# A change to a kernel

A Trainium2 kernel in Tile. Each change is traced through the code before it is run; then its result is given, and at the end why.

## The inputs

From the reference program:

~~~python
D_MODEL = 1024
BATCH = 1
SEQ = 1024
DEPTH = 2
N_MIXERS = 2
N_GLA = (DEPTH + 1) // 2
N_DIFF = DEPTH // 2
GLA_HEADS = 4
GLA_DK = D_MODEL // 2
GLA_DV = D_MODEL
GLA_HK = GLA_DK // GLA_HEADS
GLA_HV = GLA_DV // GLA_HEADS
GLA_GATE_RANK = 16
GLA_TAU = 16.0
GLA_CHUNK = 64
DIFF_HEADS = 8
DIFF_HEAD_DIM = D_MODEL // (2 * DIFF_HEADS)
Q_BLOCK = 128
D_FF = -(-8 * D_MODEL // (3 * 256)) * 256
NORM_EPS = 1e-6
SUBLN_EPS = 1e-5
kernel_name = "hybrid_gla_diffattn_swiglu"
_drawn_inputs = setup_inputs
def setup_inputs(seed: int = 0) -> dict:
    key = jax.random.key(seed)
    ks = jax.random.split(key, 20)
    D = D_MODEL
    def w(k, shape, fan_in):
        return jax.random.normal(k, shape, jnp.float32) * fan_in ** -0.5
    def gain(k, shape):
        return 1.0 + 0.02 * jax.random.normal(k, shape, jnp.float32)
    gla_in_w = 2 * GLA_DK + 2 * GLA_DV
    return {
        "x": jax.random.normal(ks[0], (BATCH, SEQ, D), jnp.float32),
        "gla_w_in": w(ks[1], (N_GLA, D, gla_in_w), D),
        "gla_w_gate_a": w(ks[2], (N_GLA, D, GLA_GATE_RANK), D),
        "gla_w_gate_b": w(ks[3], (N_GLA, GLA_GATE_RANK, GLA_DK), GLA_GATE_RANK),
        "gla_b_gate": 0.1 * jax.random.normal(ks[4], (N_GLA, GLA_DK), jnp.float32),
        "gla_norm": gain(ks[5], (N_GLA, GLA_HV)),
        "gla_w_out": w(ks[6], (N_GLA, GLA_DV, D), GLA_DV),
        "diff_w_in": w(ks[7], (N_DIFF, D, 3 * D), D),
        "diff_lam_q1": 0.1 * jax.random.normal(ks[8], (N_DIFF, DIFF_HEAD_DIM), jnp.float32),
        "diff_lam_k1": 0.1 * jax.random.normal(ks[9], (N_DIFF, DIFF_HEAD_DIM), jnp.float32),
        "diff_lam_q2": 0.1 * jax.random.normal(ks[10], (N_DIFF, DIFF_HEAD_DIM), jnp.float32),
        "diff_lam_k2": 0.1 * jax.random.normal(ks[11], (N_DIFF, DIFF_HEAD_DIM), jnp.float32),
        "diff_norm": gain(ks[12], (N_DIFF, 2 * DIFF_HEAD_DIM)),
        "diff_w_out": w(ks[13], (N_DIFF, D, D), D),
        "norm_mixer": gain(ks[14], (DEPTH, D)),
        "norm_ffn": gain(ks[15], (DEPTH, D)),
        "ffn_w_in": w(ks[16], (DEPTH, D, 2 * D_FF), D),
        "ffn_w_out": w(ks[17], (DEPTH, D_FF, D), D_FF),
        "norm_final": gain(ks[18], (D,)),
    }
def setup_inputs(seed=0):
    import zlib
    import numpy as np
    out = dict(_drawn_inputs(seed))
    spreads = {}
    factors = {'gla_norm': 3.797,
     'diff_lam_k1': 8.0,
     'diff_lam_q2': 8.0,
     'diff_norm': 6.419,
     'norm_ffn': 2.761,
     'norm_final': 2.902}
    for name, (base, spread) in spreads.items():
        noise = np.random.default_rng([zlib.crc32(name.encode()), seed]).standard_normal(out[name].shape)
        drawn = base * np.exp(spread * noise) if base else spread * noise
        out[name] = __import__('jax').numpy.asarray(drawn.astype(out[name].dtype))
    for name, factor in factors.items():
        out[name] = (out[name] * factor).astype(out[name].dtype)
    return out
~~~

## The kernel

This version passes the check below. Parts that the changes do not touch are left out, as marked.

~~~python
import math
from contextlib import ExitStack
import concourse.bass as bass
import concourse.tile as tile
from concourse import mybir
from concourse._compat import with_exitstack
F32 = mybir.dt.float32
F32R = mybir.dt.float32r
BF16 = mybir.dt.bfloat16
U8 = mybir.dt.uint8
AF = mybir.ActivationFunctionType
ALU = mybir.AluOpType
AX = mybir.AxisListType
P = 128
S = 1024
D = 1024
KD = D // P
NH = 2
HT = S // NH
# ... lines 20 to 25 left out
NG = 5
# ... lines 27 to 29 left out
def merge(main, filler):
    if not main:
        return list(filler)
    out, done = [], 0
    n, k = len(main), len(filler)
    for i, f in enumerate(main):
        out.append(f)
        upto = (i + 1) * k // n
        out.extend(filler[done:upto])
        done = upto
    return out
def emit(steps):
    for f in steps:
        f()
@with_exitstack
def trunk_kernel(ctx: ExitStack, tc: tile.TileContext, xT, gin, gv, ga, gb, gout,
# ... lines 46 to 49 left out
    xpool = ctx.enter_context(tc.tile_pool(name="xpool", bufs=1))
    hpool = ctx.enter_context(tc.tile_pool(name="hpool", bufs=1))
    tmp = ctx.enter_context(tc.tile_pool(name="tmp", bufs=2))
# ... lines 53 to 62 left out
    xt = [[xpool.tile([P, HT], F32, name=f"x{k}_{s}") for s in range(NH)] for k in range(KD)]
    def load_x(s, ks=range(KD)):
        for k in ks:
            nc.sync.dma_start(out=xt[k][s], in_=xT[k * P:(k + 1) * P, s * HT:(s + 1) * HT])
# ... lines 67 to 78 left out
    def lam_consts():
        lamb = tmp.tile([P, HT], F32, name="sq", bufs=2)[:, :256].rearrange("p (a b) -> p a b", a=4)
        nc.scalar.dma_start(out=lamb, in_=lamv.partition_broadcast(P))
        pr = tmp.tile([P, HT], F32, name="sq", bufs=2)[:, :128].rearrange("p (a b) -> p a b", a=2)
        for i in range(2):
            nc.vector.tensor_tensor(out=pr[:, i, :], in0=lamb[:, 2 * i, :], in1=lamb[:, 2 * i + 1, :], op=ALU.mult)
        nc.vector.reduce_sum(out=dots, in_=pr, axis=AX.X)
        nc.scalar.activation(out=dots, in_=dots, func=AF.Exp)
        nc.vector.tensor_tensor(out=neglam, in0=dots[:, 1:2], in1=dots[:, 0:1], op=ALU.subtract)
        nc.vector.tensor_scalar(out=neglam, in0=neglam, scalar1=-LAMBDA_INIT, scalar2=None, op0=ALU.add)
        nc.vector.tensor_scalar(out=gdiff, in0=vec[:, 42:43], scalar1=1.0 - LAMBDA_INIT, scalar2=None,
                                op0=ALU.mult)
    wpool = ctx.enter_context(tc.tile_pool(name="wpool", bufs=1))
    dram = ctx.enter_context(tc.tile_pool(name="dram", bufs=1, space=bass.MemoryType.DRAM))
    PS = {}
    def psum(pc, *pools):
        for name, bufs in pools:
            PS[name] = pc.enter_context(tc.tile_pool(name=name, bufs=bufs, space=bass.MemoryType.PSUM,
                                                     reuse_waits="tile"))
    def bank(name="A"):
        return PS[name].tile([P, HT], F32, name=f"ps{name}")
    turn = {"i": 3}
    def raw_w():
        return wpool.tile([P, 1024], F32, name="wraw", bufs=2)
    def w_set(i):
        return [wpool.tile([P, 1024], F32R, name=f"w{i}{c}") for c in "hl"]
    def load_w(src, sub=nc.vector.tensor_tensor):
        raw = raw_w()
        hi, lo = w_set(turn["i"])
        turn["i"] = (turn["i"] + 1) % NW
        nc.sync.dma_start(out=raw, in_=src)
        nc.scalar.copy(out=hi, in_=raw)
        tmp_last["w"] = sub(out=lo, in0=raw, in1=hi.bitcast(F32), op=ALU.subtract).ins
        return hi, lo
    def split(hi, lo, src):
        ins = nc.scalar.copy(out=hi, in_=src)
        nc.vector.tensor_tensor(out=lo, in0=src, in1=hi.bitcast(F32), op=ALU.subtract)
        return ins
    def mm3(ps, ahi, alo, bhi, blo, start, stop):
        mm(ps, ahi, bhi, start=start, stop=False)
        mm(ps, ahi, blo, start=False, stop=False)
        mm(ps, alo, bhi, start=False, stop=stop)
    tmp_last = {}
    def exp_ln_table():
        return tc.keep_in_program_order(nc.scalar.preload_act_table_set("natural_log_exp_and_others"))
    def scratch(name):
        return tmp.tile([P, HT], F32, name=name, bufs=2 if name == "sq" else 1)
    def rstd_of(sqsum, n, eps, pool, rs=None, t=None, c=slice(0, HT), parts=False):
        ps = bank(pool)[:, c]
        sqsum = sqsum[:, c]
        if parts:
            hi = tmp.tile([P, HT], F32R, name="sq", bufs=2)[:, c]
            lo = tmp.tile([P, HT], F32R, name="rs", bufs=1)[:, c]
            nc.scalar.copy(out=hi, in_=sqsum)
            nc.vector.tensor_tensor(out=lo, in0=sqsum, in1=hi.bitcast(F32), op=ALU.subtract)
            mm(ps, onesr, hi, start=True, stop=False)
            mm(ps, onesr, lo, start=False, stop=True)
# ... lines 136 to 138 left out
        rstd_chain(ps, rs, (t or scratch("sq"))[:, c], n, eps)
        return rs
    def rstd_chain(ps, rs, t, n, eps):
        nc.scalar.activation(out=rs, in_=ps, func=AF.Ln, scale=1.0 / n, bias=eps6 if eps == 1e-6 else eps5)
        tmp_last["rs"] = nc.scalar.activation(out=rs, in_=rs, func=AF.Exp, scale=-0.5).ins
        nc.vector.scalar_tensor_tensor(out=t, in0=ps, scalar=n * eps, in1=rs, op0=ALU.add, op1=ALU.mult)
        nc.vector.scalar_tensor_tensor(out=t, in0=t, scalar=-0.5 / n, in1=rs, op0=ALU.mult, op1=ALU.mult)
        nc.vector.scalar_tensor_tensor(out=rs, in0=t, scalar=1.5, in1=rs, op0=ALU.add, op1=ALU.mult)
    def squares(s, ks, acc=None, c=slice(0, HT)):
        for k in ks:
            sq = scratch("sq") if acc else scratch("sqacc")
            nc.scalar.activation(out=sq[:, c], in_=xt[k][s][:, c], func=AF.Square)
            if acc:
                tmp_last["sq"] = nc.vector.tensor_tensor(out=acc[:, c], in0=acc[:, c], in1=sq[:, c], op=ALU.add).ins
            acc = acc or sq
        return acc
    def rms_stats(s, rs=None):
        return rstd_of(squares(s, range(KD)), D, 1e-6, "A", rs)
    hh = [[None] * NH for _ in range(KD)]
    hl = [[None] * NH for _ in range(KD)]
    def norm_h(gcol, s):
        rs = rms_stats(s)
        for k in range(KD):
            t = tmp.tile([P, HT], F32, name="sq", bufs=2)
            nc.vector.scalar_tensor_tensor(out=t, in0=xt[k][s], scalar=vec[:, gcol + k:gcol + k + 1],
                                           in1=rs, op0=ALU.mult, op1=ALU.mult)
            hh[k][s] = hpool.tile([P, HT], F32R, name=f"hh{k}_{s}")
            hl[k][s] = hpool.tile([P, HT], F32R, name=f"hl{k}_{s}")
            split(hh[k][s], hl[k][s], t)
    def h_of(s):
        return [hh[k][s] for k in range(KD)], [hl[k][s] for k in range(KD)]
    def proj_half(w, s, ps, ks=range(KD)):
        hi, lo = w
        for k in ks:
            mm3(ps, hi[:, k * P:(k + 1) * P], lo[:, k * P:(k + 1) * P], hh[k][s], hl[k][s],
                k == 0, k == KD - 1)
    def out_half(wts, acts, s, m, ps=None):
        ps = bank() if ps is None else ps
        n = len(wts)
        for i, ((hi, lo), (ah, al)) in enumerate(zip(wts, acts)):
            mm3(ps, hi[:, m * P:(m + 1) * P], lo[:, m * P:(m + 1) * P], ah, al, i == 0, i == n - 1)
        nc.vector.tensor_tensor(out=xt[m][s], in0=xt[m][s], in1=ps, op=ALU.add)
    def first_weights(layer, s):
        w = []
        for i in range(2):
            raw = raw_w()
            nc.sync.dma_start(out=raw, in_=fin[layer, i * DFT])
            blk = []
            for j in range(2):
                hi, lo = [hpool.tile([P, HT], F32R, name=f"h{c}{2 * i + j}_{s}") for c in "hl"]
                split(hi, lo, raw[:, j * HT:(j + 1) * HT])
                blk += [(hi[:, o:o + P], lo[:, o:o + P]) for o in range(0, HT, P)]
            w.append(blk)
        return {"g": w[0], "u": w[1]}
    pcA = ExitStack()
    psum(pcA, ("A", 3), ("B", 5))
    with ExitStack() as pc:
        gp = pc.enter_context(tc.tile_pool(name="gp", bufs=1))
        spare = {"s": None, "i": 0}
        def work():
# ... lines 199 to 203 left out
            return hpool.tile([P, HT], F32, name="u", tag=f"h{'hl'[i % 2]}{i // 2}_{spare['s']}")
# ... lines 205 to 210 left out
        def load_gate():
            hi, lo = load_w(ga)
            v = lambda t: t.rearrange("p (k c) -> p k c", c=P)[:, :, 16:32]
            nc.vector.tensor_copy(out=v(hi), in_=v(lo))
            return hi
        def gate1_steps(w, s, ps):
            def one(k):
                for h in (hh[k][s], hl[k][s]):
                    mm(ps, w[:, k * P:(k + 1) * P], h, start=k == 0 and h is hh[k][s],
                       stop=k == KD - 1 and h is hl[k][s])
            return [lambda k=k: one(k) for k in range(KD)]
        scale = {}
        def first_tokens(k):
            x, g = xt[k][0], vec[:, k:k + 1]
            hh[k][0], hl[k][0] = [hpool.tile([P, HT], F32R, name=f"h{c}{k}_0") for c in "hl"]
            nc.scalar.mul(hh[k][0], x, g)
            nc.vector.scalar_tensor_tensor(out=hl[k][0], in0=x, scalar=g, in1=hh[k][0].bitcast(F32), op0=ALU.mult,
                                           op1=ALU.subtract)
            scale["acc"] = squares(0, [k], scale.get("acc"))
        def first_scale():
            acc = scale["acc"]
            ps = bank("B")[:, :CPH]
            for t in range(CPH):
                mm(ps[:, t:t + 1], acc[:, t * P:(t + 1) * P], ones[:, :1], start=True, stop=True)
            scale["row"] = rstd_of(acc, D, 1e-6, "B", hpool.tile([P, HT], F32, name="hl7_1"))
            scale["col"], t = [gp.tile([P, CPH], F32, name=f"scale{i}") for i in range(2)]
            rstd_chain(ps, scale["col"], t, D, 1e-6)
        def scaled(out, ps, s, f=None):
# ... lines 239 to 244 left out
            elif f is None:
# ... lines 246 to 252 left out
        def gate1(s):
            ps = bank()
            emit(gate1_steps(load_gate(), s, ps))
# ... lines 256 to 282 left out
        def norm_late():
            with tc.issue_after(tl["done", GH - 2].ins):
                norm_h(0, 1)
        def norm_early():
            with tc.issue_after(tl["done", NU - 2].ins):
                norm_h(16, 0)
        def qkv_steps(u):
            s, h = divmod(u, GH)
            steps = []
            def qk(which, idx):
                w = load_w(gin[idx])
                ps = bank()
                proj_half(w, s, ps)
                qk_out(which, u, ps)
            def vstep(t, c):
                if t == 0:
                    c["w"] = [load_w(gv[h, i]) for i in range(2)]
                if t % 2 == 0:
                    c["ps"] = bank()
# ... lines 302 to 304 left out
                for k in range(KD):
                    hi, lo = c["w"][k // 4]
                    j = (k % 4) * 256
                    mm3(ps, hh[k][s][:, o:o + P], hl[k][s][:, o:o + P], hi[:, j:j + 256], lo[:, j:j + 256],
                        k == 0, k == KD - 1)
# ... lines 310 to 326 left out
        def r_steps(u):
            s, h = divmod(u, GH)
            def rstep(vt):
                w = load_w(gin[8 + 2 * h + vt])
                ps = bank()
# ... lines 332 to 336 left out
        def unit_steps(u):
# ... lines 338 to 341 left out
            def gate():
                zp = bank("B")
# ... lines 344 to 351 left out
                nc.vector.scalar_tensor_tensor(out=gk, in0=zp, scalar=0.0, in1=e, op0=ALU.min, op1=ALU.subtract)
                bp = bank("B")
# ... lines 354 to 358 left out
            def level(m):
# ... lines 360 to 369 left out
                ps = bank("B")
                nc.vector.tensor_tensor(out=L1, in0=bv[:, :, 1, :], in1=mid, op=ALU.subtract)
                if m > 1:
                    nc.vector.tensor_tensor(out=L0, in0=mid, in1=bv[:, :, 0, :], op=ALU.subtract)
# ... lines 374 to 382 left out
                for t in range(CPH):
                    ns = slice(t * nb, (t + 1) * nb)
# ... lines 385 to 396 left out
            def diag():
                q, k = tl["q", u], tl["k", u]
                ps = bank("B")
                for t in range(CPH):
                    sl = slice(t * P, (t + 1) * P)
                    mm(ps[:, sl], k[:, sl], q[:, sl], start=True, stop=True)
                nc.vector.copy_predicated(out=at, mask=masks[0], data=ps)
            def kdec():
# ... lines 405 to 408 left out
                nc.vector.tensor_tensor(out=kd.rearrange("p (c t) -> p c t", t=P),
                                        in0=b3[:, :, P - 1:P].broadcast_to([P, CPH, P]), in1=b3, op=ALU.subtract)
                nc.scalar.activation(out=kd, in_=kd, func=AF.Exp)
                nc.vector.tensor_tensor(out=kd, in0=kd, in1=k, op=ALU.mult)
                tp = bank("B")
# ... lines 414 to 424 left out
            def state():
                kdT, last = c["kdT"], c["last"]
                for t in range(c["n"]):
                    if t % 2 == 0:
                        kv = bank("B")
# ... lines 430 to 438 left out
                    else:
                        nc.vector.scalar_tensor_tensor(out=st, in0=tl["s", h, cc], scalar=last[:, t:t + 1],
                                                       in1=kvp, op0=ALU.mult, op1=ALU.add)
                    tl["s", h, cc + 1] = st
            def outp(vt):
                ps = bank("B")
                vs = slice(vt * P, (vt + 1) * P)
                for t in range(CPH):
                    cc = s * CPH + t
                    sl = slice(t * P, (t + 1) * P)
# ... lines 449 to 454 left out
            def norm():
                for vt in range(2):
                    nc.scalar.activation(out=tl["r", u, vt], in_=tl["r", u, vt], func=AF.Silu)
                with tc.issue_after(exp_ln_table().ins):
                    norm2()
            def norm2():
                acc = tmp.tile([P, HT], F32, name="sqacc", bufs=1)
                sq = tmp.tile([P, HT], F32, name="sq", bufs=2)
                nc.scalar.activation(out=acc, in_=c["o", 0], func=AF.Square)
                nc.scalar.activation(out=sq, in_=c["o", 1], func=AF.Square)
                nc.vector.tensor_tensor(out=acc, in0=acc, in1=sq, op=ALU.add)
                rs = rstd_of(acc, 256, 1e-6, "B")
                for vt in range(2):
# ... lines 468 to 473 left out
                    tl["done", u] = split(oh, ol, o)
# ... lines 475 to 488 left out
        def out_steps(*us):
# ... lines 490 to 496 left out
            return [lambda m=m: one(m) for m in range(KD)]
        nc.scalar.preload_act_table_set("natural_log_exp_and_others")
        w0 = [load_gate()]
        for k in range(KD):
# ... lines 501 to 504 left out
        tmp_last["w0"] = tmp_last["w"]
        pss = [bank("A"), bank("B"), bank("B")]
        gate = gate1_steps(w0[0], 0, pss[0])
        for i, k in [(0, 0), (0, 1), (0, 2), (1, 0), (1, 1), (0, 3), (1, 2), (1, 3), (0, 4), (2, 0), (1, 4), (2, 1),
# ... lines 509 to 512 left out
            elif i == 0:
# ... lines 514 to 519 left out
        emit(qkv_steps(0))
        with tc.issue_after(tmp_last["w0"]):
# ... lines 522 to 528 left out
        for u in range(NU):
# ... lines 530 to 533 left out
            elif 0 < u < NU - 2:
# ... lines 535 to 537 left out
            spare["s"] = {0: 1, 1: 1, 2: 1, 4: 0, 5: 0, 6: 0}.get(u)
# ... lines 539 to 545 left out
            emit(merge(st, fill))
            if u == NU - 1:
                first0 = first_weights(0, 1)
        emit(out_steps(NU - 1))
    def swiglu(layer, gcol, first_w, last, first=0):
        a, b = first, 1 - first
        KH = KD // 2
        JS = range(KH)
        ND = 2
        tt = nc.vector.tensor_tensor
        with ExitStack() as pc:
            fp = pc.enter_context(tc.tile_pool(name=f"fp{layer}", bufs=1, reuse_waits="tile"))
            acts, W, st, B, c = {}, {0: first_w}, {}, {}, {}
            def ftile(name, shape=HT, dt=F32, bufs=1):
                return fp.tile([P, shape], dt, name=name, bufs=bufs)
            def blocks(hi, lo, n, o=0):
                return [(hi[:, o + j * P:o + (j + 1) * P], lo[:, o + j * P:o + (j + 1) * P]) for j in range(n)]
            def load_raw(i):
                raw = raw_w()
                nc.sync.dma_start(out=raw, in_=fin[layer, i])
                return raw
            def silu_tile():
                return wpool.tile([P, 1024], F32, name="w3l")[:, :HT]
            def split_blocks(i, raw):
                hi, lo = w_set(i)
                split(hi, lo, raw)
                return blocks(hi, lo, KD)
            def prep_gate(f):
                raw = load_raw(f)
                g = split_blocks(0, raw)
                W[f] = {"raw_g": raw, "A11": g[:KH], "A12": g[KH:]}
            def prep_up(f):
                w = W[f]
                rg = w["raw_g"]
                ru = load_raw(DFT + f)
                n = HT
                u = wpool.tile([P, 1024], F32R, name="w3h")
                split(u[:, :n], u[:, n:], ru[:, n:])
                w["A22"] = blocks(u[:, :n], u[:, n:], KH)
                tt(out=rg[:, :n], in0=rg[:, :n], in1=ru[:, :n], op=ALU.subtract)
                tt(out=ru[:, :n], in0=ru[:, :n], in1=ru[:, n:], op=ALU.add)
                tt(out=ru[:, n:], in0=ru[:, n:], in1=rg[:, :n], op=ALU.subtract)
                s12 = split_blocks(1, ru)
                tt(out=rg[:, n:], in0=rg[:, n:], in1=ru[:, n:], op=ALU.subtract)
                s34 = split_blocks(2, rg)
                w["S1"], w["S2"], w["S3"], w["S4"] = s12[:KH], s12[KH:], s34[:KH], s34[KH:]
            def prep_direct(f):
                W[f] = {"g": split_blocks(0, load_raw(f)), "u": split_blocks(1, load_raw(DFT + f))}
            def direct(f, s, ks, hs):
                pg, pu = bank("B"), bank("B")
                n = len(ks)
                for i, k in enumerate(ks):
                    for ps, w in ((pg, W[f]["g"]), (pu, W[f]["u"])):
                        mm3(ps, *w[k], *hs[k], i == 0, i == n - 1)
                return pg, pu
            def direct_out(f, s, pg, pu):
                sg = silu_tile()
                nc.scalar.activation(out=sg, in_=pg, func=AF.Silu)
                finish(f, s, sg, pu)
            def prod(ps, f, wn, bn, cont=False):
                for i, ((ah, al), (bh, bl)) in enumerate(zip(W[f][wn], B[bn])):
                    s = i == 0 and not cont
                    mm(ps, ah, bh, start=s, stop=False, skip_group_check=cont)
                    mm(ps, ah, bl, start=False, stop=False, skip_group_check=cont)
                    mm(ps, al, bh, start=False, stop=i == KH - 1, skip_group_check=cont)
            def p1(f):
                d = st[f] = {}
                d["A"] = bank("B")
                prod(d["A"], f, "A11", "B11")
                d["p1"] = tmp.tile([P, HT], F32, name="rs", bufs=1)
                tmp_last["p1"] = nc.scalar.copy(out=d["p1"], in_=d["A"]).ins
            def p2(f):
                d = st[f]
                prod(d["A"], f, "A12", "B21", cont=True)
                d["sg"] = silu_tile()
                nc.scalar.activation(out=d["sg"], in_=d["A"], func=AF.Silu)
            def p4(f):
                d = st[f]
                d["D"] = bank("B")
                prod(d["D"], f, "A22", "T4")
            def p6(f):
                d = st[f]
                d["B"] = bank("B")
                prod(d["B"], f, "S2", "T2")
                d["u2"] = scratch("sq")
                tt(out=d["u2"], in0=d["p1"], in1=d["B"], op=ALU.add)
            def p5(f):
                d = st[f]
                d["C"] = bank("B")
                prod(d["C"], f, "S1", "T1")
                d["p5"] = scratch("sqacc")
                tmp_last["p5"] = nc.scalar.copy(out=d["p5"], in_=d["C"]).ins
            def p7(f):
                d = st[f]
                prod(d["B"], f, "S3", "T3", cont=True)
                d["u3"] = scratch("sq")
                tt(out=d["u3"], in0=d["p1"], in1=d["B"], op=ALU.add)
                tt(out=d["p1"], in0=d["u3"], in1=d["D"], op=ALU.add)
                finish(f, a, d["p1"], d["sg"])
            def p3(f):
                d = st[f]
                prod(d["C"], f, "S4", "B22", cont=True)
                tt(out=d["u2"], in0=d["u2"], in1=d["C"], op=ALU.add)
# ... lines 649 to 702 stand in the diff
                op(out=s3, in0=a11, in1=a21, op=ALU.subtract)
                op(out=s2, in0=s1, in1=a11, op=ALU.subtract)
                op(out=s4, in0=a12, in1=s2, op=ALU.subtract)
                return raw, sm
            def chunk(g, i, loaded=None):
                raw, sm = loaded or chunk_load(g, i)
                w = SB[g, i] = {}
                def put(names, hi, lo, o, src):
                    n = len(names) * CW
                    ins = split(hi[:, o:o + n], lo[:, o:o + n], src)
                    for k, nm in enumerate(names):
                        w[nm] = blocks(hi, lo, 2, o + k * CW)
                    if names[0] == "S3":
                        tmp_last["S"] = ins.ins
                if g < NG - 1:
                    k = i % 2 * 2
                    put(("S3", "S2", "S4", "S1"), *w_set(k + 1), 0, sm)
                    put(("A11", "A12", "A22"), *w_set(k), 0, raw[:, CW:])
                else:
                    ws = w_set(i)
                    put(("A11", "A12"), *ws, 0, raw[:, CW:3 * CW])
                    put(("A22",), *t_tiles(4, i), 0, raw[:, 3 * CW:])
                    put(("S3", "S2"), *ws, HT, sm[:, :2 * CW])
                    put(("S4", "S1"), *[hpool.tile([P, HT], F32R, name=f"h{x}{i}_{b}") for x in "hl"], 0,
                        sm[:, 2 * CW:])
            PR = {1: ("A11", "B11", "u", ((0, a),)), 6: ("S2", "T2", "u", ((0, b),)), 7: ("S3", "T3", "u", ((4, b),)),
# ... lines 729 to 739 stand in the diff
                    bh, bl = bh[:, c], bl[:, c]
                    mm(ps, ah, bh, start=s, stop=False, skip_group_check=cont)
                    mm(ps, ah, bl, start=False, stop=False, skip_group_check=cont)
                    mm(ps, al, bh, start=False, stop=j == 1, skip_group_check=cont)
                for o, s in tg:
                    tt(out=xt[i + o][s][:, c], in0=xt[i + o][s][:, c], in1=ps, op=ALU.add)
            def direct_weights(half):
                w = [[], []]
                for f in range(2):
                    raw = raw_w()
                    nc.sync.dma_start(out=raw, in_=foutd[layer, f])
                    for mh in range(2):
                        k = 2 * mh + f
                        if half == a:
                            t = t_tiles(4, k)
                        else:
                            t = [hpool.tile([P, HT], F32R, name=f"h{x}{KH + k}_{b}") for x in "hl"]
                        split(*t, raw[:, mh * HT:(mh + 1) * HT])
                        w[mh].append(t)
                return w
            def direct_acts(s):
                for j in range(2):
                    if s == a:
                        hi, lo = [hpool.tile([P, HT], F32R, name=f"h{x}{j}_{a}") for x in "hl"]
                    else:
                        hi, lo = [ftile(f"e{2 * j + i}", dt=F32R) for i in range(2)]
                    raw = lo.bitcast(F32)
# ... lines 767 to 785 stand in the diff
                                               in1=c["rs"], op0=ALU.mult, op1=ALU.mult)
                return t
# ... lines 788 to 796 stand in the diff
                    h[KH + j] = [hpool.tile([P, HT], F32R, name=f"h{x}{KH + j}_{b}") for x in "hl"]
                    split(*h[KH + j], normed(KH + j, c["t2"][j]))
                c["t3"] = [t[:, o:o + HT] for t in w_temp(4) for o in (0, HT)]
                for j in JS:
                    h[j] = ftile(f"t3h{j}", dt=F32R), ftile(f"t4l{j}", dt=F32R)
                    split(*h[j], normed(j, c["t3"][j]))
# ... lines 803 to 814 stand in the diff
                    split(*B[f"T{n}"][j], c[f"t{n}"][j])
            prep_direct(1)
            h = [(hh[k][a], hl[k][a]) for k in range(KD)]
            B["B11"], B["B21"] = h[:KH], h[KH:]
            ps = [direct(0, a, range(KD), h)]
            c["rs"] = rms_stats(b, ftile(f"t2l{KH - 1}"))
            ps.append(direct(1, a, range(KD), h))
            h = norm_b()
            with tc.issue_after(tmp_last["rs"]):
                for f in range(ND):
                    direct_out(f, a, *ps[f])
            for f in (1, 0):
                direct_out(f, b, *direct(f, b, list(range(KH, KD)) + list(JS), h))
            prep_gate(ND)
            prep_up(ND)
            combos()
            t_split(2)
            p1(ND)
            p6(ND)
# ... lines 834 to 839 stand in the diff
                t_split(3)
            p4(ND)
            p7(ND)
            p3(ND)
            for f in list(range(ND + 1, DFT - 3)) + [DFT - 2, DFT - 1, DFT - 3]:
                prep_gate(f)
                prep_up(f)
# ... lines 847 to 868 stand in the diff
            order = sorted((7 * (4 * g + i) + at[n], g, i, n) for g in range(NG - 1) for i in range(4) for n in at)
            at = {1: 0, 6: 3, 7: 6, 4: 9, 2: 2}
            t0 = 7 * 4 * (NG - 1)
            order += sorted((t0 + 5 * i + at[n], NG - 1, i, n) for i in range(4) for n in at)
            pend = []
            for t, g, i, n in order:
                if n == 1:
# ... lines 876 to 888 stand in the diff
            assert not pend
            wd = direct_weights(b)
            with tc.issue_after(tmp_last["silu"]):
# ... lines 892 to 898 stand in the diff
        norm_h(8, 0)
        direct()
    swiglu(0, 16, first0, to_attention)
    pcA.close()
    with ExitStack() as pc:
        turn["i"] = 3
        ap = pc.enter_context(tc.tile_pool(name="ap", bufs=1, reuse_waits="tile"))
        psum(pc, ("S", 2), ("O", 1), ("C", 1), ("A", 2))
        ql = [[ap.tile([P, HT], F32R, name=f"ql{i}_{m}") for m in range(2)] for i in range(2)]
        for i in range(2):
            for m in range(2):
                nc.gpsimd.memset(ql[i][m][64:128, :].bitcast(F32), 0.0)
        tl = {}
        scale = 64 ** -0.5
        def dproj_steps(n):
            cq, ck, cv = {}, {}, {}
            def qstep(s):
                if "w" not in cq:
                    cq["w"] = load_w(din[n])
                ps = bank()
                proj_half(cq["w"], s, ps)
                for m in range(2):
                    src = ps[64 * m:64 * m + 64, :]
                    hi = ap.tile([P, HT], F32R, name=f"qh{m}", bufs=2)
                    nc.scalar.copy(out=hi[0:64, :], in_=src)
                    nc.scalar.copy(out=hi[64:128, :], in_=src)
                    nc.vector.tensor_tensor(out=ql[s][m][0:64, :], in0=src, in1=hi[0:64, :].bitcast(F32),
                                            op=ALU.subtract)
                    tl["q", n, s, m] = (hi, ql[s][m])
            def kstep(s):
                if "w" not in ck:
                    ck["w"] = load_w(din[DH + n])
                ps = bank()
                proj_half(ck["w"], s, ps)
                for m in range(2):
                    src = ps[64 * m:64 * m + 64, :]
                    kk = ap.tile([P, HT], F32R, name=f"kk{m}", bufs=3)
                    nc.scalar.copy(out=kk[0:64, :], in_=src)
                    nc.vector.tensor_tensor(out=kk[64:128, :], in0=src, in1=kk[0:64, :].bitcast(F32),
                                            op=ALU.subtract)
                    tl["k", n, s, m] = kk
            def vstep(t):
                if t == 0:
                    cv["w"] = [load_w(dv[n // 2, i]) for i in range(2)]
                    tl["v", n // 2] = ap.tile([P, 8, 256], F32, name="vd", bufs=1)
                if t % 2 == 0:
                    cv["ps"] = bank()
                ps = cv["ps"][:, (t % 2) * 256:(t % 2 + 1) * 256]
                s, o = t // CPH, (t % CPH) * P
                for k in range(KD):
                    hi, lo = cv["w"][k // 4]
                    j = (k % 4) * 256
                    mm3(ps, hh[k][s][:, o:o + P], hl[k][s][:, o:o + P], hi[:, j:j + 256], lo[:, j:j + 256],
                        k == 0, k == KD - 1)
                if t % 2 == 1:
                    nc.scalar.copy(out=tl["v", n // 2][:, t - 1:t + 1, :].rearrange("p a b -> p (a b)"),
                                   in_=cv["ps"])
            Q = [lambda s=s: qstep(s) for s in range(NH)]
            K = [lambda s=s: kstep(s) for s in range(NH)]
            V = [lambda t=t: vstep(t) for t in range(8)] if n % 2 == 0 else []
            return Q, K, V
        def att_steps(n, s):
            v = n % 2
            c = {}
            def scores(i):
                W = (i + 1) * P
                o = (i % CPH) * P
                sums = []
                for m in range(2):
                    qh, qlo = tl["q", n, s, m]
                    sp = PS["S"].tile([P, S], F32, name="sp")
                    for b in range((W + HT - 1) // HT):
                        w = min(HT, W - b * HT)
                        kk = tl["k", n, b, m]
                        out = sp[:, b * HT:b * HT + w]
                        lastb = b * HT + w == W
                        mm(out, qh[:, o:o + P], kk[:, :w], start=True, stop=False)
                        mm(out, qlo[:, o:o + P], kk[:, :w], start=False, stop=not lastb)
                        if lastb:
                            mm(sp[:, W - P:W], identb, cmask, start=False, stop=True)
                    mx = ap.tile([P, 1], F32, name="mx", bufs=4)
                    nc.vector.reduce_max(out=mx, in_=sp[:, :W], axis=AX.X)
# ... lines 981 to 992 left out
                nc.vector.scalar_tensor_tensor(out=p0[:, :W], in0=p1[:, :W], scalar=sums[1], in1=p0[:, :W],
                                               op0=ALU.mult, op1=ALU.add)
            def values(i):
# ... lines 996 to 998 left out
                for b0 in range(0, i + 1, 4):
                    nb = min(4, i + 1 - b0)
                    tp = bank("C")
# ... lines 1002 to 1004 left out
                if o == 0:
                    c["op"] = bank("O")
# ... lines 1007 to 1009 left out
            def dnorm():
                if (n, s) == (DH - 1, 0):
                    o, sq, rs, t = [hpool.tile([P, HT], F32, name=f"h{x}_0") for x in ("h4", "l4", "h5", "l5")]
                else:
                    o, rs, t = scratch("sqacc"), None, None
                    sq = scratch("sq")
                nc.scalar.copy(out=o, in_=c["op"])
                nc.scalar.activation(out=sq, in_=o, func=AF.Square)
                rs = rstd_of(sq, 128, 1e-5, "C", rs, t, parts=n < DH - 1)
                nc.vector.scalar_tensor_tensor(out=o, in0=o, scalar=gdiff, in1=rs, op0=ALU.mult, op1=ALU.mult)
                if n == DH - 1:
                    oh, ol = [hpool.tile([P, HT], F32R, name=f"h{x}{7 - s}_0") for x in "hl"]
                else:
                    i = 2 * s + 1 if n == DH - 2 else 2 * (n % 2) + s
                    oh, ol = [ap.tile([P, HT], F32R, name=f"do{x}{i}") for x in "hl"]
                split(oh, ol, o)
# ... lines 1026 to 1029 left out
        def dout_steps(ns, s, wout):
# ... lines 1031 to 1037 left out
                        wout["ps"] = PS["S"].tile([P, S], F32, name="sp")
                    ps = wout["ps"][:, m % 2 * HT:(m % 2 + 1) * HT]
                out_half([wout[n] for n in ns], [tl["on", n, s] for n in ns], s, m, ps)
            return [lambda m=m: one(m) for m in range(KD)]
# ... lines 1042 to 1044 left out
        w = [{} for _ in range(DH)]
# ... lines 1046 to 1066 left out
        emit([Qs[0][0], Ks[0][0]])
        with tc.issue_after(tmp_last["w"]):
            norm_h(8, 1)
        emit(Vs[0][:4])
        steps = [att_steps(*blk[0]) for blk in blocks]
        steps[0][0][0]()
        for i, (blk, fill, tail, after) in enumerate(blocks):
            sc, va, dn = steps[i]
            main = [sc[1], va[0], sc[2], va[1], sc[3], va[2]]
            if blk == (DH - 2, 1):
                emit(merge(main, fill) + [Ks[DH - 1][1], Qs[DH - 1][1]])
            else:
                emit(merge(main, fill))
            if i + 1 < len(blocks):
                steps[i + 1][0][0]()
            emit(tail + [va[3], dn] + after)
        first1 = first_weights(1, 0)
        norm_h(24, 1)
        emit(dout_steps(range(DH - 4, DH), 0, w[DH - 2]))
    def out_tiles():
        for i in range(2 * NW):
            yield wpool.tile([P, 1024], F32, name=f"w{i // 2}{'hl'[i % 2]}")
        for i in range(4, 2 * KD):
            yield hpool.tile([P, HT], F32, name=f"h{'hl'[i % 2]}{i // 2}_1")
    outs = out_tiles()
    def final(s, rs, c, pool):
        w = c.stop - c.start
        for k in range(KD):
# ... lines 1095 to 1097 left out
            x, y, g = xt[k][s][:, c], o[:, i:i + w], vec[:, 32 + k:33 + k]
# ... lines 1099 to 1107 left out
    def finish(direct, blocks):
        cols = slice(0, HT // 2), slice(HT // 2, HT)
        spare = [[hpool.tile([P, HT], F32, name=f"h{x}{k}_1") for x in "hl"] for k in range(2)]
        rs = rms_stats(1)
        direct()
        final(1, rs, slice(0, HT), range(KD))
        blocks(5)
        acc = squares(0, range(KD // 2, KD))
        blocks(3, cols[0])
        squares(0, range(KD // 2), acc, cols[0])
        blocks(3, cols[1])
        rs = [rstd_of(acc, D, 1e-6, "A", *spare[0], c=cols[0])]
        squares(0, range(KD // 2), acc, cols[1])
        rs.append(rstd_of(acc, D, 1e-6, "A", *spare[1], c=cols[1]))
        final(0, rs[0], cols[0], (1, 3, 5, 7))
        final(0, rs[1], cols[1], (1, 5))
    psum(ctx, ("B", 5), ("A", 3))
    swiglu(1, 24, first1, finish, first=1)
def _layout(i):
# ... lines 1127 to 1151 left out
    nd = NG * 4 * P
    w = fo[:, :nd].reshape(2, NG, 2, 2, P, 2, 4, P).transpose(0, 1, 6, 4, 5, 2, 3, 7)
    w = w.reshape(2, NG, 4, P, 4, 2 * P)[:, :, :, :, [2, 0, 1, 3], :]
    out["foutc"] = f(w.reshape(2, NG, 4, P, 1024))
# ... lines 1156 to 1158 left out
    for j, v in enumerate((a["norm_mixer"][0], a["norm_mixer"][1], a["norm_ffn"][0], a["norm_ffn"][1],
# ... lines 1160 to 1185 left out
~~~

## The check

Each version is built for the chip and then run in the instruction-level simulator with its race detector on. The run must end, and the outputs must be finite and agree with the reference within bounds. A version can fail by a data race, a semaphore race, a deadlock, NaN or inf, wrong values, a read of memory that it has not written, or a refusal by the build. The simulator fills memory that was never written with NaN and refuses most reads of bytes that still belong to an earlier tile. Tile gives a tile its slot at its first write; tiles of one tag take their slots in the order in which the code first writes them, while other ready work may be reordered; a deadlock over slots is found when the kernel is built.

## Change 1, to the kernel above

~~~diff
--- before.py
+++ after.py
@@ -649,54 +649,78 @@
                 tmp_last["silu"] = nc.scalar.activation(out=d["u2"], in_=d["u2"], func=AF.Silu).ins
                 tt(out=d["u3"], in0=d["u3"], in1=d["p5"], op=ALU.add)
                 finish(f, b, d["u3"], d["u2"])
+            def etile():
+                c["e"] = c.get("e", -1) + 1
+                return ftile(f"e{c['e'] % 4}")
+            def keep(g, o, t):
+                nc.sync.dma_start(out=stash[g][:, o * HT:(o + 1) * HT], in_=t)
             def finish(f, s, up, gate):
                 g, r = divmod(f, 4)
-                e = ftile(f"e{c.setdefault('e', 0) % 4}")
-                c["e"] += 1
+                j = r % 2
+                d = blk.setdefault((g, j), {})
+                if g < NG and r < 2 and s == b:
+                    if ("keep", g) not in blk:
+                        blk["keep", g] = ftile("raw0", 1024), ftile("raw1", 1024)
+                    d["B12"], d["T1"] = [t[:, j * HT:(j + 1) * HT] for t in blk["keep", g]]
+                    e = d["B12"]
+                else:
+                    e = etile()
                 tt(out=e, in0=up, in1=gate, op=ALU.mult)
-                o = (r // 2 * 2 + (s == b)) * 1024 + r % 2 * HT
-                nc.sync.dma_start(out=stash[g][:, o:o + HT], in_=e)
-            stash = [dram.tile([P, 4096], F32, name=f"stash{layer}_{g}") for g in range(NG + 1)]
-            X, SB = {}, {}
+                if g == NG:
+                    return keep(g, 2 * (s == b) + j, e)
+                put = lambda n, t: keep(g, 2 * NAMES.index(n) + j, t)
+                if s == a:
+                    d["ea"] = e
+                    put("B21" if r > 1 else "B11", e)
+                elif r < 2:
+                    tt(out=d["T1"], in0=e, in1=d["ea"], op=ALU.subtract)
+                    put("T1", d["T1"])
+                else:
+                    put("B22", e)
+                    tt(out=d["B12"], in0=e, in1=d["B12"], op=ALU.subtract)
+                    put("T3", d["B12"])
+                    t2, t4 = etile(), etile()
+                    tt(out=t2, in0=e, in1=d["T1"], op=ALU.subtract)
+                    put("T2", t2)
+                    tt(out=t4, in0=d["ea"], in1=t2, op=ALU.subtract)
+                    put("T4", t4)
+            stash = [dram.tile([P, 7168 if g < NG else 2048], F32, name=f"stash{layer}_{g}") for g in range(NG + 1)]
+            NAMES = ("B11", "T1", "T2", "B22", "B21", "T3", "T4")
+            X, SB, blk = {}, {}, {}
             def slots(g):
                 ft = lambda ns: [[ftile(f"t{n}{x}{j}", dt=F32R) for x in "hl"] for n in ns for j in JS]
                 ht = lambda ks, s: [[hpool.tile([P, HT], F32R, name=f"h{x}{k}_{s}") for x in "hl"] for k in ks]
                 if g % 2 == 0:
-                    t = ht(range(2, KD), a) + ft((2, 3))
-                    order = ("B11", "T3", "T2", "B22", "T1", "B21", "T4")
+                    w4 = [wpool.tile([P, 1024], F32R, name=f"w4{x}") for x in "hl"]
+                    t = ([[t[:, o:o + HT] for o in (0, HT)] for t in w4] + ht(range(2, 4), a) + ft((2,)) + ht(range(4, KD), a) +
+                         ft((3,))[:2])
                 else:
                     t = ht(range(KD), b) + ft((4,)) + ht(range(2), a)
-                    order = ("T2", "T3", "T4", "T1", "B22", "B21", "B11")
-                return {n: t[2 * i:2 * i + 2] for i, n in enumerate(order)}
+                return {n: t[2 * i:2 * i + 2] for i, n in enumerate(NAMES)}
             def stash_steps(g):
-                R = {}
-                sub = nc.gpsimd.tensor_tensor
-                def load():
-                    X[g] = slots(g)
-                    R.update(zip(("B11", "B12", "B21", "B22"),
-                                 [wpool.tile([P, 1024], F32, name=f"w4{x}") for x in "hl"] +
-                                 [ftile(f"raw{i}", 1024) for i in range(2)]))
-                    for i, n in enumerate(("B11", "B12", "B21", "B22")):
-                        nc.sync.dma_start(out=R[n], in_=stash[g][:, i * 1024:(i + 1) * 1024])
+                def load(names):
+                    X.setdefault(g, {})
+                    for n in names:
+                        X[g][n] = X["slots", g][n]
+                        for j in range(2):
+                            o = (2 * NAMES.index(n) + j) * HT
+                            nc.sync.dma_start(out=X[g][n][j][1].bitcast(F32), in_=stash[g][:, o:o + HT])
                 def sp(n, j):
                     def go():
-                        split(*X[g][n][j], R[n][:, j * HT:(j + 1) * HT])
+                        hi, lo = X[g][n][j]
+                        split(hi, lo, lo.bitcast(F32))
                     if g == 0:
                         return go()
                     with tc.issue_after(tmp_last["S"]):
                         go()
-                def comb(n, x, y):
-                    dst = {"T1": "B11", "T3": "B12", "T2": "B22", "T4": "B21"}[n]
-                    sub(out=R[dst], in0=R[x], in1=R[y], op=ALU.subtract)
-                    R[n] = R[dst]
+                def slot():
+                    X["slots", g] = slots(g)
                 sps = lambda n: [lambda j=j: sp(n, j) for j in range(2)]
-                return ([load] + sps("B11") + [lambda: comb("T1", "B12", "B11")] + sps("B22") +
-                        [lambda: comb("T3", "B22", "B12"), lambda: comb("T2", "B22", "T1")] + sps("T1") +
-                        sps("B21") + sps("T2") + [lambda: comb("T4", "B21", "T2")] + sps("T3") + sps("T4"))
+                return load, slot, sum([sps(n) for n in NAMES], [])
             def chunk_load(g, i):
                 raw, sm = raw_w(), ftile("sums", 1024)
                 nc.sync.dma_start(out=raw, in_=foutc[layer, g, i])
-                op = nc.gpsimd.tensor_tensor
+                op = tt if (g, i) < (0, 2) else nc.gpsimd.tensor_tensor
                 a21, a11, a12, a22 = [raw[:, k:k + CW] for k in range(0, 1024, CW)]
                 s3, s2, s4, s1 = [sm[:, k:k + CW] for k in range(0, 1024, CW)]
                 op(out=s1, in0=a21, in1=a22, op=ALU.add)
@@ -729,11 +753,15 @@
                   4: ("A22", "T4", "u", ((4, a),)), 5: ("S1", "T1", "v", ((4, b),)), 3: ("S4", "B22", "v", ((0, b),)),
                   2: ("A12", "B21", "w", ((0, a),))}
             PB = {}
-            def oprod(g, i, n, pools, c=slice(0, HT)):
+            def oprod(g, i, n, c=slice(0, HT)):
                 wn, xn, bk, tg = PR[n]
-                cont = n not in (1, 5, 2)
-                if not cont:
-                    PB[g, i, bk] = bank(pools[bk])
+                cont = n not in (1, 5)
+                if n == 2:
+                    PB[g, i, bk] = WB[i]
+                    if g < NG - 1:
+                        tg = ()
+                elif not cont:
+                    PB[g, i, bk] = bank("B")
                 ps = PB[g, i, bk][:, c]
                 for j, ((ah, al), (bh, bl)) in enumerate(zip(SB[g, i][wn], X[g][xn])):
                     s = j == 0 and not cont
@@ -767,19 +795,23 @@
                     nc.sync.dma_start(out=raw, in_=stash[NG][:, (s == b) * 1024 + j * HT:(s == b) * 1024 + (j + 1) * HT])
                     split(hi, lo, raw)
                     acts[4 * NG + j, s] = hi, lo
+            WB = {}
             def direct_outp(w, s, ms):
                 for m in ms:
-                    ps = bank()
+                    ps = bank("B" if s == a and m == 3 or s == a and m > 3 else "A")
                     o = m % 4 * P
                     for j, (hi, lo) in enumerate(w[m // 4]):
                         mm3(ps, hi[:, o:o + P], lo[:, o:o + P], *acts[4 * NG + j, s], j == 0, j == 1)
-                    tt(out=xt[m][s], in0=xt[m][s], in1=ps, op=ALU.add)
+                    if s == a and m < 4:
+                        WB[m] = ps
+                    else:
+                        tt(out=xt[m][s], in0=xt[m][s], in1=ps, op=ALU.add)
             def t_tiles(n, j):
                 if n == 1:
                     return [hpool.tile([P, HT], F32R, name=f"h{x}{j}_{b}") for x in "hl"]
                 return [ftile(f"t{n}{x}{j}", dt=F32R) for x in "hl"]
             def whole(t, k):
-                nc.gpsimd.tensor_tensor(out=t, in0=hh[k][a].bitcast(F32), in1=hl[k][a].bitcast(F32), op=ALU.add)
+                tt(out=t, in0=hh[k][a].bitcast(F32), in1=hl[k][a].bitcast(F32), op=ALU.add)
                 return t
             def normed(k, t):
                 nc.vector.scalar_tensor_tensor(out=t, in0=xt[k][b], scalar=vec[:, gcol + k:gcol + k + 1],
@@ -788,9 +820,6 @@
             def w_temp(i):
                 return [wpool.tile([P, 1024], F32, name=f"w{i}{x}") for x in "hl"]
             def norm_b():
-                with tc.issue_after(tmp_last["sq"]):
-                    c["t1"] = [whole(ftile(f"t4h{j}"), j) for j in JS]
-                    c["t4"] = [whole(ftile(f"t3l{j}"), KH + j) for j in JS]
                 h = {}
                 c["t2"] = [t[:, o:o + HT] for t in w_temp(2) for o in (0, HT)]
                 for j in JS:
@@ -803,12 +832,17 @@
                 B["B22"] = [h[KH + j] for j in JS]
                 return h
             def combos():
-                t1, t2, t3, t4 = c["t1"], c["t2"], c["t3"], c["t4"]
+                t1 = c["t1"] = [whole(ftile(f"t4h{j}"), j) for j in JS]
+                t2, t3 = c["t2"], c["t3"]
                 for j in JS:
                     tt(out=t1[j], in0=t3[j], in1=t1[j], op=ALU.subtract)
-                    nc.gpsimd.tensor_tensor(out=t3[j], in0=t2[j], in1=t3[j], op=ALU.subtract)
+                    tt(out=t3[j], in0=t2[j], in1=t3[j], op=ALU.subtract)
                     tt(out=t2[j], in0=t2[j], in1=t1[j], op=ALU.subtract)
-                    nc.gpsimd.tensor_tensor(out=t4[j], in0=t4[j], in1=t2[j], op=ALU.subtract)
+            def combos4():
+                t2 = c["t2"]
+                t4 = c["t4"] = [whole(ftile(f"t3l{j}"), KH + j) for j in JS]
+                for j in JS:
+                    tt(out=t4[j], in0=t4[j], in1=t2[j], op=ALU.subtract)
             def t_split(n):
                 B[f"T{n}"] = [t_tiles(n, j) for j in JS]
                 for j in JS:
@@ -834,6 +868,7 @@
             t_split(1)
             p2(ND)
             with tc.issue_after(tmp_last["p1"]):
+                combos4()
                 t_split(4)
             p5(ND)
             with tc.issue_after(tmp_last["p1"]):
@@ -847,22 +882,25 @@
                 p1(f)
                 p4(f)
                 if f == DFT - 3:
+                    load0, slot0, split0 = stash_steps(0)
+                    slot0()
+                    load0(NAMES[:1])
+                    emit(split0[:2])
                     direct_acts(a)
-                    s0 = stash_steps(0)
-                    s0[0]()
-                    c0 = chunk_load(0, 0)
                     wd = direct_weights(a)
                 p6(f)
                 p2(f)
                 for p in (p5, p7, p3) if f != DFT - 3 else (p7, p5, p3):
                     p(f)
+            load0(NAMES[1:])
+            c0 = chunk_load(0, 0)
+            direct_outp(wd, a, range(4))
             with tc.issue_after(tmp_last["p5"]):
+                emit(split0[2:4])
                 chunk(0, 0, c0)
-            emit(s0[1:12])
-            with tc.issue_after(tmp_last["p5"]):
-                direct_outp(wd, a, range(3))
-                emit(s0[12:])
-                direct_outp(wd, a, range(3, KD))
+                emit(split0[4:10])
+                direct_outp(wd, a, range(4, KD))
+                emit(split0[10:])
             chunk(0, 1)
             direct_acts(b)
             at = {1: 0, 5: 1, 6: 3, 3: 4, 2: 5, 7: 6, 4: 9}
@@ -876,13 +914,15 @@
                     M = 4 * g + i + 1
                     if i == 0 and g < NG - 1:
                         emit(pend)
-                        pend = stash_steps(g + 1)
+                        load, slot, pend = stash_steps(g + 1)
+                        slot()
+                        load(NAMES)
                         done = 0
                     if 1 < M < 4 * NG:
                         chunk(*divmod(M, 4))
-                oprod(g, i, n, {"u": "B", "v": "A", "w": "A"})
+                oprod(g, i, n)
                 if pend:
-                    done += 20
+                    done += 14
                     emit(pend[:done // 28])
                     pend = pend[done // 28:]
                     done %= 28
@@ -892,7 +932,7 @@
                 pre = exp_ln_table()
             with tc.issue_after(pre.ins):
                 last(lambda: direct_outp(wd, b, range(KD)),
-                     lambda n, *c: [oprod(NG - 1, i, n, {"v": "B"}, *c) for i in range(4)])
+                     lambda n, *c: [oprod(NG - 1, i, n, *c) for i in range(4)])
     def to_attention(direct, blocks):
         for n in (5, 3):
             blocks(n)
~~~

### Trace

1. The diff, in order.
   - `finish`: forms T1..T4 as the blocks are made, using tags e0..e3, raw0 and raw1; the stash grows to 7168 columns.
   - `slots`: even groups use w4h/w4l, h2..h7 of half a, t2 and part of t3; odd groups are remapped.
   - `stash_steps`: DMAs go straight into each `lo` tile, which is then split in place.
   - `chunk_load`: Vector for chunks (0,0) and (0,1).
   - `oprod`: product 2 goes into `WB[i]`; u and v use pool B.
   - `direct_outp`: leaves four sums in PSUM.
   - `norm_b`/`combos`: GpSimd work moves to Vector, and T4 moves to `combos4`.
   - Driver: loads, splits, and a pacing of 14.

2. Algebra. Does the new `finish` give the old combinations? Old: T1=B12-B11, T3=B22-B12, T2=B22-T1, T4=B21-T2. New: `in0=e, in1=d["ea"]` at r<2 is B12-B11. At r>1, `d["B12"]` becomes B22-B12, `t2` is e-T1, and `t4` is ea-t2 with ea replaced by B21. All four match.

3. Call order. D_FF=2816 gives 22 blocks. f=0,1 finish as (0,a),(1,a),(1,b),(0,b). The keep pair is made at (1,b), and `ea` exists for both j. f=2: a, then b. The last blocks run 18, 20, 21, 19. f=20,21 have g=5=NG and return early, so keys (4,0) and (4,1) stay intact for f=19, where r=3 and j=1.

4. Is an e tile reused while still needed? f=0,1 take e0,e1. f=2 takes e2 (ea), e3 (B22), e0 (t2), e1 (t4). The final subtract reads e2 and e0 and writes e1. A bottom block spans exactly four distinct tags. A top block's ea is read at the same f's b call, or after one more etile in the f=0,1 case. Raw0/raw1 of group g are last used at r=3, and group g+1 first asks for them at its r=0.

5. Stash indexing. `keep(g, 2 * NAMES.index(n) + j, ...)` tops out at index 13, columns 6656..7168, inside the tile. `load` uses the same index. All seven names are put for both j: B11 and T1 at r<2, the others at r>1. For NG, `2*(s==b)+j` times 512 equals the `direct_acts` offset.

6. Slots. Even: each w4 tile gives one pair of halves, so w4h and w4l are B11's two pairs. h2,h3 are T1; t2 holds T2 and B22; h4..h7 hold B21 and T3; t3's first two are T4: 2+2+4+4+2=14. The other t3 handles are never written, so they take no slot. Odd: 8+4+2=14. Even and odd tags are disjoint.

7. Who still owns those tags at the first load? w4 was `c["t3"]`, last read in `t_split(3)`. h2..h7 of a were B11/B21 of the input, last read in p1 and p2 of f=19. p2(19) precedes `load0(NAMES[1:])`, and the early load takes only B11 into w4. t2 and t3 were last read in p6 and p7.

8. In-place split: DMA fills `lo`, ACT copies it to `hi`, Vector writes `lo` minus `hi` over `lo`. Matmul operands are therefore written as F32R by engines; `direct_acts` already uses that form. The dependencies are Tile's.

9. Later loads. `load(NAMES)` for g+1 is written at time 28g, but product 4 of (g-1,3) reads T4 at 28g-7+9=28g+2. Does the new T4 DMA precede an old read and lock up? The DMA waits for the old tile's release. That product needs only weights, T4 already loaded and its u bank with the earlier products and their adds done, so no cycle forms. All other names were read by 28g-1.

10. Chunk (4,0) is written at time 105 and takes h0 of b (B11 of g=3, read at 105) and t4 pair 0 (B21, product 2 at 110). Under the old map h0 was T2, read at 108, and t4 pair 0 was B22, read at 109. Product 2 at 110 depends only on its operands and WB. The adds between are separate ready Vector work, which may pass the waiting split. Chunks (4,1) to (4,3), at 112, 117 and 122, meet h and t4 tags read by 111.

11. Pacing. From time 84 to before 112 there are 28 products, counting (2,3)'s product 4 and excluding (3,3)'s. 28×14/28=14 splits, exactly all of pend before (4,0,1). Before time 28 there are 27 products, since (0,3)'s product 4 comes at 30, and the rest goes out by `emit(pend)`. `assert not pend` holds.

12. PSUM. WB holds A's three banks and one B bank. B keeps four: two overlapping u and one v at most. `direct_outp` for a, m≥4 cycles through B. Nothing asks for A until product 2 of group 4 has been evacuated. `blocks(5)` needs four B banks after the u banks are free.

13. Does accumulation into WB survive? `direct_outp` writes all 512 columns with start=True. The Trainium skill's PSUM page says the bits stay set until the next first_mm in that bank × quadrant, and no other group enters a held bank. Product 2 is `cont`, with `skip_group_check`. Intermediate groups have `tg = ()`; group 4 adds the sum once to xt[i][a], the row that `direct_outp` skipped. It is counted once.

14. `combos`/`combos4`. T1 and T3 are formed as before. `combos4` reads `c["t2"]`, which lives in w2h/w2l. `prep_up(ND)` has already asked for new w2 tiles, so its third split waits for `combos4`. Could that close a cycle? `combos4` needs hh/hl of a, t2 and t3l tags; p1, p6 and p2 use w0 and w1. S3 and S4 are first needed in p7 and p3, later. t3l passes to `t_split(3)` after `t_split(4)` has read it, and t4h is free after `t_split(1)`. No cycle.

15. The tail in layer 1. `final(1, ...)` runs before `blocks(5)`, while T1 sits in h2,h3 of half 1. `out_tiles` yields ten w tiles first, and one per k needs eight. w4 holds only B11, already used by product 1. The tile-taking lines of `final` are left out.

16. Weighing. Riskiest is the held set of PSUM banks with the T4 loads written ahead of the last read. The counts in steps 9 and 12 and the bit rule in step 13 close them. What remains is slot scheduling in the builder. The forecast is that the version passes.

Verdict before the run: it passes the check (chance of passing: 80 in 100).

### Result

The version passed the check. It also gave the right result on a Trainium2 chip.

## Why change 1 passed

A near version deadlocked:

~~~text
DeadlockException: Deadlock detected!
Tile w4h_7584 (needed by I-7618, InstTensorCopy from kernel.py::114) is waiting for a slot of tag 'w4h' (without tag= or offset=, a tile's tag is its name) of pool 'wpool' (bufs=1); all of that tag's slots are held by w4h_7585.
Tile w4l_7586 (needed by I-7620, InstTensorCopy from kernel.py::114) is waiting for a slot of tag 'w4l' (without tag= or offset=, a tile's tag is its name) of pool 'wpool' (bufs=1); all of that tag's slots are held by w4l_7587.
[cut]
~~~

From that version to this one:

~~~diff
--- before.py
+++ after.py
@@ -692,6 +692,7 @@
                 ht = lambda ks, s: [[hpool.tile([P, HT], F32R, name=f"h{x}{k}_{s}") for x in "hl"] for k in ks]
                 if g % 2 == 0:
-                    t = ([[wpool.tile([P, 1024], F32R, name=f"w4{x}")[:, o:o + HT] for o in (0, HT)] for x in "hl"] +
-                         ht(range(2, 4), a) + ft((2,)) + ht(range(4, KD), a) + ft((3,))[:2])
+                    w4 = [wpool.tile([P, 1024], F32R, name=f"w4{x}") for x in "hl"]
+                    t = ([[t[:, o:o + HT] for o in (0, HT)] for t in w4] + ht(range(2, 4), a) + ft((2,)) + ht(range(4, KD), a) +
+                         ft((3,))[:2])
                 else:
                     t = ht(range(KD), b) + ft((4,)) + ht(range(2), a)
~~~

The place most easily broken is group 0's first operand, B11, in `slots`. Each entry of `t` is a (hi, lo) pair, and both halves must be live together: `load` sends the DMA into `X[g][n][j][1]`, then `split(hi, lo, lo.bitcast(F32))` copies `lo` into `hi`. The line `w4 = [wpool.tile([P, 1024], F32R, name=f"w4{x}") for x in "hl"]` makes one tile per tag, and `[t[:, o:o + HT] for o in (0, HT)]` cuts both halves from it. One slot per tag (`bufs=1`) is then enough.

The near version called `wpool.tile` inside the loop over `o`, so each half was its own tile of the same tag. The DMA into `lo` is that pair's first write and takes the slot. The copy into `hi` needs a second slot, but the holder cannot be released, since that copy reads it. The message fits: `w4h_7584` is needed by I-7618, an InstTensorCopy, and waits for `w4h_7585`; likewise `w4l_7586` waits for `w4l_7587`. The pairing of these numbers with `hi` and `lo` is likely, since the message does not name the halves.

The deciding rule is in the message and the stated slot rule: a tag's slots go to tiles at first write, and `bufs=1` gives one.

The trace in hindsight. The forecast was right. Step 6 reads the deciding line correctly ("each w4 tile gives one pair of halves"), and step 8 sees the split in place, but neither asks what would follow if the halves were separate tiles of one tag. Step 16 ranks the PSUM banks and T4 loads as riskiest and leaves this place out.

The recount agrees: 14 pairs in either map, 28 products and so 14 splits before time 112, 27 products before time 28, T4 read at 28g+2.

Step 15's ten w tiles and eight takes rest on left-out lines, the value of `NW` and the body of `final`. The result settles that doubt and the slot-scheduling doubt of step 16 for this version.

To carry over. When a change packs two buffers into halves of one tile of a `bufs=1` tag, check that `tile()` is called once per tag and sliced afterwards; a call per half makes two tiles, and a copy from one to the other then waits for its own source's slot.
